# Two-layer block with pooling, sliding-window and latent attention, gated merge and feed-forward

A Trainium2 kernel in raw Bass, and a series of changes to it. Each change is traced through the code, then its result is given.

The kernel runs two identical layers, each engine except sync inside its own `Fori(0, DEPTH)` loop. The sync engine streams weight units through the four slots of `raw`; the scalar engine copies each into `WH`, the vector engine forms the remainder in `WL`, and the tensor engine sums three products per chunk. PSUM banks 4 to 7 rotate over dense tiles under `tile_full` and `tile_free`, while banks 0 to 3 hold norm statistics and then attention scores and transposes. Most statistics go from a `stat_one` matmul to `root`, which writes one of the two halves of `stdk`, and from there to `recip` and a multiply that raises `stat_applied`. Ordering between engines comes from counted semaphores, and inside the layer loops most targets are offset by the layer index.

## The inputs

The reference program's inputs, by name, type and shape:

~~~text
x_prompt: float32 [1, 256, 1024]
x_sample: float32 [1, 64, 1024]
cache_mla_latent: float32 [2, 1, 512, 256]
cache_mla_krope: float32 [2, 1, 512, 32]
cache_swa_k: float32 [2, 1, 128, 2, 64]
cache_swa_v: float32 [2, 1, 128, 2, 64]
state_pool: float32 [2, 1, 15, 512]
rel_bias: float32 [32, 8]
norm_mix: float32 [2, 1024]
w_in: float32 [2, 1024, 5024]
pool_w: float32 [2, 4, 128, 128]
pool_scale: float32 [2, 512]
swa_q_norm: float32 [2, 64]
swa_k_norm: float32 [2, 64]
swa_sink: float32 [2, 8]
mla_q_norm: float32 [2, 384]
mla_w_qup: float32 [2, 384, 768]
mla_kv_norm: float32 [2, 256]
mla_w_kvup: float32 [2, 256, 1024]
mla_qk_q_norm: float32 [2, 96]
mla_qk_k_norm: float32 [2, 96]
w_branch_pool: float32 [2, 512, 1024]
w_branch_swa: float32 [2, 512, 1024]
w_branch_mla: float32 [2, 512, 1024]
w_out: float32 [2, 1024, 1024]
norm_ffn: float32 [2, 1024]
w_gate_up: float32 [2, 1024, 5632]
w_down: float32 [2, 2816, 1024]
~~~

## The kernel

This version passes the check below. Parts that the changes do not touch are left out, as marked.

~~~python
import math
import concourse.bass as bass
import numpy as np
from concourse import mybir
F32 = mybir.dt.float32
F32R = mybir.dt.float32r
ALU = mybir.AluOpType
ACT = mybir.ActivationFunctionType
AX = mybir.AxisListType
ds = bass.ds
DEPTH, D, SEQ, DEC, PAST = 2, 1024, 256, 64, 512
T = SEQ + DEC
KC = D // 128
DFF = 2816
FC = DFF // 128
EPS = 1e-6
CHUNK, WINDOW, BAND = 64, 128, 192
MH, QK, NOPE, ROPE = 8, 96, 64, 32
NKEY = SEQ + DEC + PAST
KP = NKEY // 2
SK = (DEC + PAST) // 2
POOLS = (2, 4, 8, 16)
HIST = 15
FULLW = HIST + SEQ + HIST + DEC
MSCALE = 1.0 / math.sqrt(QK)
U_KV, U_KR, U_QL, U_KVK, U_KVV, U_POOL, U_SK, U_SV, U_SQ, U_PW, U_QUP, U_GATE, U_MERGE, U_OUT, U_FFN, U_DOWN = (
    0, 2, 3, 6, 7, 8, 12, 13, 14, 18, 19, 22, 38, 58, 66, 110)
NU = 132
RING = 4
LEAD = 3
T_KV, T_KR, T_QL, T_K, T_V, T_POOL, T_SK, T_SV, T_SQ, T_TV, T_PY, T_Q, T_ATT, T_MERGE, T_FFN = (
    0, 2, 3, 6, 14, 21, 25, 26, 27, 31, 33, 37, 45, 70, 102)
NT = 146
ITEMS = 9
GATES_OF = [2, 2, 2, 2, 2, 1, 1, 1, 1]
GATE0 = [2, 4, 6, 8, 10, 12, 13, 14, 15]
def gate_tile(g):
    if g < 2:
        return T_ATT + g
    i = max(k for k in range(ITEMS) if GATE0[k] <= g)
    return T_ATT + g + i
def item_tile(i):
    return T_ATT + GATE0[i] + GATES_OF[i] + i
N_KV, N_Q, N_SWK, N_SWQ, N_MQ, NNORM = 0, 3, 14, 19, 23, 31
NSTAT = NNORM + 2
def n_k(h, j):
    return (1 if h == 0 else 2 + 2 * h if h < 6 else 3 + 2 * h) + j
C_MIX, C_FFN, C_PS, C_SWQ, C_SWK, C_MQ, C_MKV, C_GQ, C_GK, C_SINK, NPAR = 0, 8, 16, 20, 21, 22, 25, 27, 28, 29, 33
K_ONES, K_BLK, K_ID, K_TAB, K_COR, K_EPS, K_ROW, K_NEG, NCST = 0, 128, 256, 384, 704, 768, 770, 898, 962
VBLK = [(0, 128), (64, 128), (256, 128), (128, 64), (192, 64), (384, 64)]
SWA = [(0, 64, 0, None), (0, 128, 0, None), (0, 192, 0, 3), (64, 192, 1, 4), (256, 192, 2, 5)]
def trunk(nc, w_all, x_in, par_in, cst_in, rb_in, oh_in, lat_in, kr_in, swk_in, swv_in, hist_in,
          y_out, lat_out, kr_out, k_out, v_out, pool_out, scratch):
    base = [(nc.sbuf_base + 63) // 64 * 64]
    def at(name, shape, dt, offset):
        return nc.alloc_sbuf_tensor_at(name, shape, dt, offset=offset)
    def size(shape):
        return int(np.prod(shape[1:])) * 4
    def sb(name, shape, dt=F32):
        t = at(name, shape, dt, base[0])
        base[0] += (size(shape) + 31) // 32 * 32
        return t
    X = sb("X", [128, KC, T])
    AH = sb("AH", [128, KC, T], F32R)
    AL = sb("AL", [128, KC, T], F32R)
    raw = sb("raw", [128, RING, 1024])
    WH = sb("WH", [128, RING, 1024], F32R)
    WL = sb("WL", [128, RING, 1024], F32R)
# ... lines 69 to 77 left out
    SQ = at("SQ", [128, 4, T], F32, r0)
# ... lines 79 to 81 left out
    V = sb("V", [128, 7, 512])
    rq = base[0]
    Q = sb("Q", [96, MH, T])
# ... lines 85 to 93 left out
    BH = at("BH", [128, KC, T], F32R, r1)
    BL = at("BL", [128, KC, T], F32R, r1 + KC * T * 4)
# ... lines 96 to 101 left out
    G = sb("G", [128, 16, T])
# ... lines 103 to 127 left out
    stdk = at("stdk", [128, 2, KP], F32, o + 2 * KP * 4)
    o += 4 * KP * 4
    assert o <= nc.sbuf_usable_end and base[0] <= nc.sbuf_usable_end, (o, base[0], nc.sbuf_usable_end)
    fa = at("fa", [128, 2, T], F32, r2)
    fb = at("fb", [128, 2, T], F32, r2 + 2 * T * 4)
    fth = at("fth", [128, 2, T], F32, r2 + 4 * T * 4)
    fab = at("fab", [128, 2, T], F32, r2 + 6 * T * 4)
    fp = at("fp", [128, 2, T], F32, r2 + 8 * T * 4)
    rb = at("rb", [32, 8], F32, r2)
    onehot = at("onehot", [32, 256], F32, r2 + 64)
    brel = at("brel", [8, 256], F32, r2 + 2048)
    psum = nc.alloc_psum_tensor("psum", [128, 8, 512], F32)
    names = """x_in par_in rb_in x_ready h_high h_ready sq_ready sq_used rstd_ready
        cache_lat cache_kr cache_k cache_v cache_hist brel_mm brel_copied brel_out bias_in
        high_ready split_ready tile_full tile_free stat_full std_ready stat_applied
        sq_kv sq_q sq_k sq_swk sq_swq sq_mq ckv_cache_high ckv_high ckv_ready kr_ready kcopied
        win_ready d_ready d_high d_low cq_high cq_ready q_roped hist_zero qz_zero
        s_full s_sub p_ready p_norm pt_full pt_copied pt_copied_act yp_high ya_high gate_ready
        msum_ready m_high m_ready wo_full ab_ready th_ready fp_ready act_high act_ready down_full down_used
        out_lat out_rest y_done dve_step pool_step""".split()
    S = {n: nc.alloc_semaphore(n) for n in names}
    raw_ready = [nc.alloc_semaphore(f"raw_ready{i}") for i in range(RING)]
    class Sems:
        pass
    s = Sems()
    s.__dict__.update(S)
    DVE_STEPS, POOL_STEPS = 70, 18
    def tbank(t):
        return 4 + t % 4
    def col(c, l, rows=slice(0, 128), n=1):
        return par[rows, ds(l * NPAR + c, n)]
    ones = cst[:, K_ONES:K_ONES + 128]
    blk = cst[:, K_BLK:K_BLK + 128]
    ident = cst[:, K_ID:K_ID + 128]
    tab = cst[:, K_TAB:K_TAB + T]
    cor = cst[:, K_COR:K_COR + 64].rearrange("p (g c) -> p g c", g=4)
    eps = cst[:, K_EPS:K_EPS + 1]
    eps64 = cst[:, K_EPS + 1:K_EPS + 2]
# ... lines 166 to 179 left out
            t = T_MERGE + 8 * r + (q if q < 2 else 2 * q - 1)
        elif u >= U_GATE:
            t = gate_tile(u - U_GATE)
        elif u >= U_QUP:
            t = T_Q + (2, 5, 7)[u - U_QUP]
        elif u == U_PW:
            t = T_PY + 3
        elif u >= U_POOL:
            t = T_POOL + u - U_POOL
        else:
            t = T_V + 6 if u == U_KVV else T_K + 7 if u == U_KVK else u
        return s.tile_full, l * NT + t + 1
    block = nc.Block()
    block.__enter__()
    @block.sync
    def _(sp):
        sp.dma_start(X[:], x_in).then_inc(s.x_in, 16)
        sp.dma_start(par[:], par_in).then_inc(s.par_in, 16)
        sp.dma_start(cst[:], cst_in).then_inc(s.par_in, 16)
        for q in range(RING):
            sp.dma_start(raw[:, q, :], w_all[q]).then_inc(raw_ready[q], 16)
        with sp.Fori(1, DEPTH * NU // RING) as i:
            for q in range(RING):
                sp.wait_ge(s.split_ready, i * RING + (q - RING + 1))
                sp.dma_start(raw[:, q, :], w_all[ds(i * RING + q, 1)].rearrange("a p n -> (a p) n")) \
                    .then_inc(raw_ready[q], 16)
        for q in range(LEAD):
            sp.wait_ge(s.split_ready, DEPTH * NU - RING + q + 1)
            sp.dma_start(raw[:, q, :], w_all[DEPTH * NU + q]).then_inc(raw_ready[q], 16)
        for h in range(2):
            sp.wait_ge(s.x_ready, 16 * DEPTH + 4 * h + 4)
            sp.dma_start(y_out[:, 4 * h:4 * h + 4, :], X[:, 4 * h:4 * h + 4, :]).then_inc(s.y_done, 16)
        sp.wait_ge(s.y_done, 32)
        sp.wait_ge(s.out_lat, 16 * DEPTH)
        sp.wait_ge(s.out_rest, 7 * 16 * DEPTH)
    @block.tensor
    def _(pe):
        mm = nc.tensor.matmul
        def products(out, slot, c0, cols, high, low, first, last):
            mm(out, WH[:, slot, c0:c0 + cols], high, start=first, stop=False)
            mm(out, WH[:, slot, c0:c0 + cols], low, start=False, stop=False)
            return mm(out, WL[:, slot, c0:c0 + cols], high, start=False, stop=last)
        def open_tile(l, t):
            if t >= 4:
                pe.wait_ge(s.tile_free, l * NT + t - 3)
        def dense(l, u, t, chunk_waits=None, wait_value=None):
            open_tile(l, t)
            pe.wait_ge(s.split_ready, l * NU + u + 1)
            out = psum[:, tbank(t), 0:T]
            for k in range(KC):
                if chunk_waits is not None:
                    pe.wait_ge(chunk_waits, wait_value + k + 1)
                last = products(out, u % RING, k * 128, 128, AH[:, k, :], AL[:, k, :], k == 0, k == KC - 1)
            last.then_inc(s.tile_full, 1)
        def stat_bank(l, idx):
            if idx >= 4:
                pe.wait_ge(s.std_ready, l * NSTAT + idx - 3)
            return idx % 4
        def stat_one(l, n, sem, value, mat, rows, sq, width):
            b = stat_bank(l, n + 1)
            pe.wait_ge(sem, value)
            mm(psum[0:rows, b, 0:width], mat, sq, start=True, stop=True).then_inc(s.stat_full, 1)
        def stat_mix(l, which):
            b = stat_bank(l, 0 if which == 0 else NSTAT - 1)
            pe.wait_ge(s.sq_used, 16 * l + 8 * which + 8)
            mm(psum[:, b, 0:T], ones, ssum[:], start=True, stop=True).then_inc(s.stat_full, 1)
        def stat_k(l, h):
            for j in range(2):
                n = n_k(h, j)
                stat_one(l, n, s.sq_k, l * 16 + 2 * h + j + 1, ones[0:96, 0:96], 96, sqk[0:96, n % 2, :], KP)
        def scores(l, i):
            if i == 0:
                pe.wait_ge(s.std_ready, l * NSTAT + NSTAT - 1)
                pe.wait_ge(s.stat_applied, l * NNORM + N_SWQ + 4)
                pe.wait_ge(s.cache_k, 16 * l + 16)
            else:
                pe.wait_ge(s.pt_copied, l * ITEMS + i)
                if i > 5:
                    pe.wait_ge(s.pt_copied_act, l * 4 + i - 5)
            if i == 5:
                pe.wait_ge(s.stat_applied, l * NNORM + NNORM)
            if i < 5:
                k0, nk, _, _ = SWA[i]
                for t in range(4):
                    last = mm(psum[:, t // 2, (t % 2) * BAND:(t % 2) * BAND + nk], qz[:, t, i, :],
                              kT[:, k0:k0 + nk], start=True, stop=True)
                last.then_inc(s.s_full, 1)
                return
            for hq in range(2):
                h = 2 * (i - 5) + hq
                for b, c0, nk in ((0, 0, 128), (1, 128, 256)):
                    mm(psum[:, hq, c0:c0 + nk], Q[0:QK, h, b * 128:b * 128 + 128], Kt[0:QK, h, 0:nk],
                       start=True, stop=False)
                    mm(psum[:, hq, c0 + nk - 64:c0 + nk], row_first, row_neg, start=False, stop=True)
                for j in range(2):
                    last = mm(psum[hq * 64:hq * 64 + 64, 2 + j, 0:SK], Q[0:QK, h, SEQ:T],
                              Kt[0:QK, h, SEQ + j * SK:SEQ + (j + 1) * SK], start=True, stop=True)
            last.then_inc(s.s_full, 1)
        def turn(l, i):
            pe.wait_ge(s.p_norm, l * ITEMS + i + 1)
            tr = nc.tensor.transpose
            if i < 5:
                second = SWA[i][3]
                for t in range(4):
                    last = tr(psum[:, 0, t * 128:t * 128 + 128], Ps[:, t, 0:128], ident)
                if second is not None:
                    for t in range(4):
                        last = tr(psum[0:64, 1, t * 128:t * 128 + 128], Ps[:, t, 128:192], ident)
            else:
                for hq in range(2):
                    for b in range(3):
                        tr(psum[:, hq, b * 128:b * 128 + 128], Pm[:, hq * 384 + b * 128:hq * 384 + b * 128 + 128], ident)
                for kk in range(4):
                    tr(psum[:, 2, kk * 128:kk * 128 + 128], Pm[:, 768 + kk * 128:896 + kk * 128], ident)
                last = tr(psum[0:64, 3, 0:128], Pm[:, 1280:1344], ident)
            last.then_inc(s.pt_full, 1)
        def values(l, i):
            t = item_tile(i)
            open_tile(l, t)
            pe.wait_ge(s.pt_copied, l * ITEMS + i + 1)
            b = tbank(t)
            if i == 0:
                pe.wait_ge(s.tile_free, l * NT + T_TV + 2)
            if i < 5:
                _, _, first, second = SWA[i]
                for kv in range(2):
                    rows = slice(kv * 64, kv * 64 + 64)
                    out = psum[rows, b, 0:256].rearrange("p (t q) -> p t q", t=4)
                    p1 = PTs[:].rearrange("k (t a q) -> k a t q", t=4, a=2)[:, kv]
                    last = mm(out, Vs[:, first, rows], p1, start=True, stop=second is None)
                    if second is not None:
                        p2 = PTs2[0:64, :].rearrange("k (t a q) -> k a t q", t=4, a=2)[:, kv]
                        last = mm(out, Vs[0:64, second, kv * 64:kv * 64 + 64], p2, start=False, stop=True)
            else:
                pe.wait_ge(s.pt_copied_act, l * 4 + i - 4)
                for hq in range(2):
                    h = 2 * (i - 5) + hq
                    rows = slice(hq * 64, hq * 64 + 64)
                    mm(psum[rows, b, 0:256], V[:, 0, h * 64:h * 64 + 64], PTm[:, hq * 384:hq * 384 + 256],
                       start=True, stop=False)
                    mm(psum[rows, b, 128:256], V[:, 1, h * 64:h * 64 + 64], PTm[:, hq * 384 + 256:hq * 384 + 384],
                       start=False, stop=True)
                    for kk in range(5):
                        n = 128 if kk < 4 else 64
                        c = 768 + kk * 128 + hq * 64
                        last = mm(psum[rows, b, SEQ:T], V[0:n, 2 + kk, h * 64:h * 64 + 64], PTm[0:n, c:c + 64],
                                  start=kk == 0, stop=kk == 4)
            last.then_inc(s.tile_full, 1)
        def gate(l, g):
            dense(l, U_GATE + g, gate_tile(g))
        def ffn_pair(l, j, q0, first=False):
            for q in (q0, q0 + 1):
                t = T_FFN + q
                pe.wait_ge(s.tile_free, l * NT + j * 4 + (t - 3))
                pe.wait_ge(s.split_ready, l * NU + j * 4 + (U_FFN + q + 1))
                slot = (U_FFN + q) % RING
                for k in range(KC):
                    if first and q == 0:
                        pe.wait_ge(s.h_ready, 16 * l + 8 + k + 1)
                    last = products(psum[:, tbank(t), 0:T], slot, k * 128, 128, AH[:, k, :], AL[:, k, :],
                                    k == 0, k == KC - 1)
                last.then_inc(s.tile_full, 1)
                if first and q == 1:
                    stat_mix(l, 1)
        pe.wait_ge(s.rb_in, 32)
        mm(psum[0:8, 0, 0:256], rb[:], onehot[:], start=True, stop=True).then_inc(s.brel_mm, 1)
        pe.wait_ge(s.par_in, 32)
        pe.wait_ge(s.brel_copied, 1)
        with pe.Fori(0, DEPTH) as l:
# ... lines 349 to 372 left out
            for kb in range(7):
# ... lines 374 to 377 left out
                for c in range(2):
# ... lines 379 to 384 left out
                    last = mm(out, kh, wl, start=False, stop=c == 1)
                last.then_inc(s.tile_full, 1)
            for q in range(10):
                dense(l, U_POOL + q, T_POOL + q)
# ... lines 389 to 392 left out
                if q == 0:
                    b = stat_bank(l, N_Q + 1)
                    pe.wait_ge(s.sq_q, l + 1)
                    for m in range(3):
                        last = mm(psum[:, b, 0:T], ones, SQ[:, m, :], start=m == 0, stop=m == 2)
                    last.then_inc(s.stat_full, 1)
            pe.wait_ge(s.tile_free, l * NT + T_SV + 1)
            pe.wait_ge(s.cache_v, 16 * l + 16)
            for half in range(2):
                t = T_TV + half
                open_tile(l, t)
                for e in range(4 * half, 4 * half + 4 - 2 * half):
                    c0, n = VBLK[e]
                    n = min(128, 448 - c0)
                    last = nc.tensor.transpose(psum[0:n, tbank(t), (e % 4) * 128:(e % 4) * 128 + 128],
                                               vT[:, c0:c0 + n], ident)
                last.then_inc(s.tile_full, 1)
            for t in range(4):
                stat_one(l, N_SWQ + t, s.sq_swq, 4 * l + t + 1, blk, 128, SQ[:, t, :], T)
            pe.wait_ge(s.split_ready, l * NU + U_PW + 1)
            for g in range(4):
                t = T_PY + g
                open_tile(l, t)
                pe.wait_ge(s.d_low, 4 * l + g + 1)
                products(psum[:, tbank(t), 0:T], U_PW % RING, g * 128, 128, dH[:, g, :], dL[:, g, :], True, True) \
                    .then_inc(s.tile_full, 1)
            pe.wait_ge(s.cq_ready, 3 * l + 3)
            for h in range(MH):
                t = T_Q + h
                open_tile(l, t)
                pe.wait_ge(s.split_ready, l * NU + U_QUP + (3 * h + 2) // 8 + 1)
                for c in range(3):
                    e = 3 * h + c
                    last = products(psum[:, tbank(t), 0:T], (U_QUP + e // 8) % RING, (e % 8) * 128, 128,
                                    cqH[:, c, :], cqL[:, c, :], c == 0, c == 2)
                last.then_inc(s.tile_full, 1)
            for g in range(2):
                gate(l, g)
                for h in range(4 * g, 4 * g + 4):
# ... lines 432 to 441 left out
            for r in range(4):
# ... lines 443 to 447 left out
                for e in range(24):
# ... lines 449 to 452 left out
                    if e % 8 == 0:
                        pe.wait_ge(s.split_ready, l * NU + u + 1)
                    yh, yl, k0 = ys[(e // 4) % 3]
                    k = k0 + e % 4
# ... lines 457 to 493 left out
    def _(act):
        A = nc.scalar.activation
        def high(l, u):
            act.wait_ge(raw_ready[u % RING], (l * (NU // RING) + u // RING + 1) * 16)
            if u >= RING:
                act.wait_ge(*used(l, u - RING))
            nc.scalar.copy(WH[:, u % RING, :], raw[:, u % RING, :]).then_inc(s.high_ready, 1)
        def norm_chunk(l, which, k):
            act.wait_ge(s.x_ready, 16 * l + 8 * which + k + 1)
            A(AH[:, k, :], X[:, k, :], ACT.Copy, scale=col((C_MIX, C_FFN)[which] + k, l)).then_inc(s.h_high, 1)
            if k >= 4:
                act.wait_ge(s.sq_used, 16 * l + 8 * which + k - 3)
            A(SQ[:, k % 4, :], X[:, k, :], ACT.Square).then_inc(s.sq_ready, 1)
        def root(l, n, rows, width, count, e=eps):
            idx = n + 1
            act.wait_ge(s.stat_full, l * NSTAT + idx + 1)
            if n == 0:
                act.wait_ge(s.rstd_ready, 2 * l + 1)
            if n >= 2:
                act.wait_ge(s.stat_applied, l * NNORM + n - 1)
            A(stdk[0:rows, n % 2, 0:width], psum[0:rows, idx % 4, 0:width], ACT.Sqrt, scale=1.0 / count,
              bias=e[0:rows]).then_inc(s.std_ready, 1)
        def root_stream(l, which):
            idx = 0 if which == 0 else NSTAT - 1
            act.wait_ge(s.stat_full, l * NSTAT + idx + 1)
            A(stdk[:, 0, 0:T], psum[:, idx % 4, 0:T], ACT.Sqrt, scale=1.0 / D, bias=eps).then_inc(s.std_ready, 1)
        def gate_tanh(l, g):
            act.wait_ge(s.tile_free, l * NT + gate_tile(g) + 1)
            A(G[:, g, :], G[:, g, :], ACT.Tanh, scale=0.5).then_inc(s.gate_ready, 1)
# ... lines 523 to 534 left out
        def turned(l, i):
            act.wait_ge(s.pt_full, l * ITEMS + i + 1)
            nc.scalar.copy(PTm[:, 768:1280], psum[:, 2, :])
            nc.scalar.copy(PTm[0:64, 1280:1408], psum[0:64, 3, 0:128]).then_inc(s.pt_copied_act, 1)
        def branch_high(l, i):
            act.wait_ge(s.tile_full, l * NT + item_tile(i) + 1)
            if i < 5:
                out = yAH[:, 0:4, i * 64:i * 64 + 64]
                src = psum[:, tbank(item_tile(i)), 0:256].rearrange("p (t q) -> p t q", t=4)
            else:
                out, src = yAH[:, i - 1, :], psum[:, tbank(item_tile(i)), 0:T]
            nc.scalar.copy(out, src).then_inc(s.ya_high, 1)
# ... lines 547 to 578 left out
        with act.Fori(0, DEPTH) as l:
# ... lines 580 to 609 left out
            for q in range(10):
# ... lines 611 to 619 left out
                if q == 5:
                    act.wait_ge(s.tile_free, l * NT + T_SK + 1)
                    A(SQ[:, 3, 0:SEQ], kT[:, 0:SEQ], ACT.Square)
                    A(SQ[:, 3, SEQ:T], kT[:, 384:448], ACT.Square).then_inc(s.sq_swk, 1)
                if q == 6:
                    root(l, N_SWK, 128, T, 64)
                    act.wait_ge(s.tile_free, l * NT + T_SV + 1)
                    for e, c0 in ((0, SEQ), (1, HIST + SEQ + DEC)):
                        act.dma_start(pool_out[ds(l * 2 + e, 1)].rearrange("a p g n -> (a p) g n"),
                                      full[:, :, c0:c0 + HIST]).then_inc(s.out_rest, 16)
                    act.wait_ge(s.cache_v, 16 * l + 16)
                    for e, c0 in ((0, 128), (1, 320)):
                        act.dma_start(v_out[ds(l * 2 + e, 1)].rearrange("a p n -> (a p) n"),
                                      vT[:, c0:c0 + WINDOW]).then_inc(s.out_rest, 16)
                if q == 7:
                    act.wait_ge(s.stat_applied, l * NNORM + N_SWK + 1)
                    act.wait_ge(s.cache_k, 16 * l + 16)
                    for e, c0 in ((0, 128), (1, 320)):
                        act.dma_start(k_out[ds(l * 2 + e, 1)].rearrange("a p n -> (a p) n"),
                                      kT[:, c0:c0 + WINDOW]).then_inc(s.out_rest, 16)
                if q < 8:
                    for j in range(2):
# ... lines 642 to 644 left out
                if q == 1:
                    act.wait_ge(s.stat_applied, l * NNORM + N_Q + 1)
                    nc.scalar.copy(cqH[:], qlr[:]).then_inc(s.cq_high, 1)
                if 1 <= q < 5:
                    act.wait_ge(s.d_ready, 4 * l + q)
                    nc.scalar.copy(dH[:, q - 1, :], tR[:, (q - 1) % 3, :]).then_inc(s.d_high, 1)
                if q >= 7:
                    act.wait_ge(s.tile_free, l * NT + T_SQ + q - 6)
                    A(SQ[:, q - 7, :], qsr[:, q - 7, :], ACT.Square).then_inc(s.sq_swq, 1)
            act.wait_ge(s.tile_free, l * NT + T_SQ + 4)
            A(SQ[:, 3, :], qsr[:, 3, :], ACT.Square).then_inc(s.sq_swq, 1)
            high(l, U_PW + LEAD)
            for t in range(4):
                root(l, N_SWQ + t, 128, T, 1.0, eps64)
            for g in range(4):
                act.wait_ge(s.tile_full, l * NT + T_PY + g + 1)
                A(yPH[:, g, :], psum[:, tbank(T_PY + g), 0:T], ACT.Copy, scale=col(C_PS + g, l)).then_inc(s.yp_high, 1)
            for u in range(U_QUP, U_QUP + 3):
                high(l, u + LEAD)
            for g in range(2):
                high(l, U_GATE + g + LEAD)
                for h in range(4 * g, 4 * g + 4):
                    n = N_MQ + h
                    act.wait_ge(s.q_roped, 8 * l + h + 1)
                    if h % 4 >= 2:
                        root(l, n - 2, 96, T, QK)
                    A(sqk[0:96, n % 2, 0:T], Q[0:96, h, :], ACT.Square).then_inc(s.sq_mq, 1)
                root(l, N_MQ + 4 * g + 2, 96, T, QK)
                root(l, N_MQ + 4 * g + 3, 96, T, QK)
            gate_tanh(l, 0)
# ... lines 675 to 687 left out
            for r in range(4):
# ... lines 689 to 691 left out
                for q in range(2):
                    m = 2 * r + q
                    act.wait_ge(s.tile_free, l * NT + t0 + q + 1)
                    A(gm[:, q, :], gm[:, q, :], ACT.Tanh, scale=0.5).then_inc(s.gate_ready, 1)
                for q in range(3):
                    high(l, u0 + 2 + q + LEAD)
# ... lines 698 to 712 left out
    def _(dve):
        v = nc.vector
        TT, STT = v.tensor_tensor, v.scalar_tensor_tensor
        step = [0]
        def link(l, ins):
            ins.then_inc(s.dve_step, 1)
            step[0] += 1
            dve.wait_ge(s.dve_step, l * DVE_STEPS + step[0])
        def low(l, u):
            dve.wait_ge(s.high_ready, l * NU + u + 1)
            TT(WL[:, u % RING, :], raw[:, u % RING, :], WH[:, u % RING, :].bitcast(F32), ALU.subtract) \
                .then_inc(s.split_ready, 1)
        def full_tile(l, t):
            dve.wait_ge(s.tile_full, l * NT + t + 1)
            return psum[:, tbank(t), :]
        def scaled(l, t, out):
            p = full_tile(l, t)
            TT(out, p[:, 0:T], rstd[:], ALU.mult).then_inc(s.tile_free, 1)
        def norm_low(l, which, k):
            dve.wait_ge(s.h_high, 16 * l + 8 * which + k + 1)
            STT(AL[:, k, :], X[:, k, :], col((C_MIX, C_FFN)[which] + k, l), AH[:, k, :].bitcast(F32),
                ALU.mult, ALU.subtract).then_inc(s.h_ready, 1)
        def stream_rstd(l, which):
            dve.wait_ge(s.std_ready, l * NSTAT + (1 if which == 0 else NSTAT))
            v.reciprocal(rstd[:], stdk[:, 0, 0:T]).then_inc(s.rstd_ready, 1)
            dve.wait_ge(s.rstd_ready, 2 * l + which + 1)
        def recip(l, n, rows, width):
            dve.wait_ge(s.std_ready, l * NSTAT + n + 2)
            r = stdk[0:rows, n % 2, 0:width]
            link(l, v.reciprocal(r, r))
            return r
        def apply_k(l, h):
            for j in range(2):
                n = n_k(h, j)
                r = recip(l, n, 96, KP)
                k = Kt[0:96, h, j * KP:(j + 1) * KP]
                STT(k, k, col(C_GK, l, slice(0, 96)), r, ALU.mult, ALU.mult).then_inc(s.stat_applied, 1)
        def merged_low(l, m):
            dve.wait_ge(s.m_high, 8 * l + m + 1)
            STT(BL[:, m, :], msum[:, m % 2, :], 0.5, BH[:, m, :].bitcast(F32), ALU.mult, ALU.subtract) \
                .then_inc(s.m_ready, 1)
        def branch_low(l, i):
            t = item_tile(i)
            dve.wait_ge(s.ya_high, l * ITEMS + i + 1)
            if i < 5:
                yh, yl = yAH[:, 0:4, i * 64:i * 64 + 64], yAL[:, 0:4, i * 64:i * 64 + 64]
                src = psum[:, tbank(t), 0:256].rearrange("p (t q) -> p t q", t=4)
            else:
                yh, yl, src = yAH[:, i - 1, :], yAL[:, i - 1, :], psum[:, tbank(t), 0:T]
            TT(yl, src, yh.bitcast(F32), ALU.subtract).then_inc(s.tile_free, 1)
        def gate_out(l, g):
            p = full_tile(l, gate_tile(g))
            TT(G[:, g, :], p[:, 0:T], rstd[:], ALU.mult).then_inc(s.tile_free, 1)
        def softmax_start(l, i):
            dve.wait_ge(s.s_full, l * ITEMS + i + 1)
            if i < 5:
                nk = SWA[i][1]
                sink = col(C_SINK, l, n=4)
                P = Ps[:, :, 0:nk]
                for b in range(2):
                    ins = TT(Ps[:, 2 * b:2 * b + 2, 0:nk],
                             psum[:, b, 0:2 * BAND].rearrange("p (t k) -> p t k", t=2)[:, :, 0:nk],
                             bias[:, 2 * b:2 * b + 2, BAND - nk:BAND], ALU.add)
                link(l, ins)
                link(l, v.tensor_reduce(small[:, 0:4], P, AX.X, ALU.max))
                link(l, TT(small[:, 4:8], small[:, 0:4], sink, ALU.max))
                TT(small[:, 8:12], sink, small[:, 4:8], ALU.subtract)
                TT(P, P, small[:, 4:8, None].to_broadcast([128, 4, nk]), ALU.subtract).then_inc(s.s_sub, 1)
                return
            v.tensor_reduce(small[:, 0:2], psum[:, 0:2, 0:128], AX.X, ALU.max)
            v.tensor_reduce(small[:, 2:4], psum[:, 0:2, 128:384], AX.X, ALU.max)
            link(l, v.tensor_reduce(small[:, 4:5], psum[:, 2:4, 0:SK], AX.XY, ALU.max))
            v.tensor_scalar(small[:, 24:29], small[:, 0:5], -MSCALE, None, ALU.mult).then_inc(s.s_sub, 1)
        def softmax_end(l, i):
            dve.wait_ge(s.p_ready, l * ITEMS + i + 1)
            if i < 5:
                nk = SWA[i][1]
                P = Ps[:, :, 0:nk]
                if nk < 128:
                    v.memset(Ps[:, :, nk:128], 0.0)
                link(l, v.tensor_reduce(small[:, 16:20], P, AX.X, ALU.add))
                link(l, TT(small[:, 20:24], small[:, 16:20], small[:, 12:16], ALU.add))
                link(l, v.reciprocal(small[:, 20:24], small[:, 20:24]))
                TT(P, P, small[:, 20:24, None].to_broadcast([128, 4, nk]), ALU.mult).then_inc(s.p_norm, 1)
                return
            link(l, v.reciprocal(small[:, 16:21], small[:, 8:13]))
            for k, (p0, n) in enumerate(((0, 128), (384, 128), (128, 256), (512, 256), (768, 576))):
                ins = v.tensor_scalar(Pm[:, p0:p0 + n], Pm[:, p0:p0 + n], small[:, 16 + k:17 + k], None, ALU.mult)
            ins.then_inc(s.p_norm, 1)
        def turned(l, i):
            dve.wait_ge(s.pt_full, l * ITEMS + i + 1)
            if i < 5:
                ins = v.tensor_copy(PTs[:], psum[:, 0, :])
                if SWA[i][3] is not None:
                    ins = v.tensor_copy(PTs2[0:64, :], psum[0:64, 1, :])
            else:
                ins = v.tensor_copy(PTm[:, 0:768].rearrange("p (a n) -> p a n", a=2), psum[:, 0:2, 0:384])
            ins.then_inc(s.pt_copied, 1)
        def ffn_pair(l, j, q0, first=False):
            p = q0 // 2
            for q, out in ((q0, fa), (q0 + 1, fb)):
                u = U_FFN + q + LEAD
                dve.wait_ge(s.high_ready, l * NU + j * 4 + (u + 1))
                TT(WL[:, u % RING, :], raw[:, u % RING, :], WH[:, u % RING, :].bitcast(F32), ALU.subtract) \
                    .then_inc(s.split_ready, 1)
                if first and q == 0:
                    stream_rstd(l, 1)
                dve.wait_ge(s.tile_full, l * NT + j * 4 + (T_FFN + q + 1))
                TT(out[:, p, :], psum[:, tbank(T_FFN + q), 0:T], rstd[:], ALU.mult).then_inc(s.tile_free, 1)
            dve.wait_ge(s.ab_ready, l * FC + j * 2 + (p + 1))
            dve.wait_ge(s.th_ready, l * FC + j * 2 + (p + 1))
            STT(fp[:, p, :], fth[:, p, :], 1.0, fab[:, p, :], ALU.add, ALU.mult).then_inc(s.fp_ready, 1)
            dve.wait_ge(s.fp_ready, l * FC + j * 2 + (p + 1))
            dve.wait_ge(s.act_high, l * FC + j * 2 + (p + 1))
            STT(actL[:, ds(j * 2 + p, 1), :].rearrange("p a n -> p (a n)"), fp[:, p, :], 0.5,
                actH[:, ds(j * 2 + p, 1), :].rearrange("p a n -> p (a n)").bitcast(F32),
                ALU.mult, ALU.subtract).then_inc(s.act_ready, 1)
        dve.wait_ge(s.brel_mm, 1)
        v.tensor_copy(brel[:], psum[0:8, 0, 0:256]).then_inc(s.brel_copied, 1)
        dve.wait_ge(s.x_in, 16)
        dve.wait_ge(s.par_in, 32)
        for k in range(KC):
            v.tensor_copy(X[:, k, :], X[:, k, :]).then_inc(s.x_ready, 1)
        for u in range(LEAD):
            dve.wait_ge(s.high_ready, u + 1)
            TT(WL[:, u, :], raw[:, u, :], WH[:, u, :].bitcast(F32), ALU.subtract).then_inc(s.split_ready, 1)
        with dve.Fori(0, DEPTH) as l:
            step[0] = 0
# ... lines 841 to 930 left out
            low(l, U_PW + LEAD)
            dve.wait_ge(s.qz_zero, l + 1)
            for t in range(4):
                r = recip(l, N_SWQ + t, 128, T)
                for hq in range(2):
                    rows = slice(hq * 64, hq * 64 + 64)
                    ins = STT(qz[rows, t, :, hq * 64:hq * 64 + 64],
                              qsr[rows, t, :].rearrange("p (c q) -> p c q", c=5), col(C_SWQ, l, rows),
                              r[rows].rearrange("p (c q) -> p c q", c=5), ALU.mult, ALU.mult)
                ins.then_inc(s.stat_applied, 1)
            for g in range(4):
                dve.wait_ge(s.yp_high, 4 * l + g + 1)
                STT(yPL[:, g, :], psum[:, tbank(T_PY + g), 0:T], col(C_PS + g, l), yPH[:, g, :].bitcast(F32),
                    ALU.mult, ALU.subtract).then_inc(s.tile_free, 1)
            for h in range(MH):
# ... lines 946 to 949 left out
                if h > 0:
                    dve.wait_ge(s.q_roped, 8 * l + h)
                TT(tR[64:96, 0, :], p[64:96, 0:T], tab[64:96], ALU.mult)
                TT(tR[64:96, 1, :], p[96:128, 0:T], tab[96:128], ALU.mult).then_inc(s.tile_free, 1)
                dve.wait_ge(s.tile_free, l * NT + T_Q + h + 1)
                TT(Q[64:96, h, :], tR[64:96, 0, :], tR[64:96, 1, :], ALU.add).then_inc(s.q_roped, 1)
            dve.wait_ge(s.out_rest, 7 * 16 * (l + 1))
            for g in range(2):
                low(l, U_GATE + g + LEAD)
                for h in range(4 * g, 4 * g + 4):
                    r = recip(l, N_MQ + h, 96, T)
                    STT(Q[0:96, h, :], Q[0:96, h, :], col(C_GQ, l, slice(0, 96)), r, ALU.mult, ALU.mult) \
                        .then_inc(s.stat_applied, 1)
                gate_out(l, g)
            dve.wait_ge(s.bias_in, 128)
            dve.wait_ge(s.stat_applied, l * NNORM + NNORM)
            for i in range(ITEMS):
                softmax_start(l, i)
                low(l, U_GATE + GATE0[i] + LEAD)
                softmax_end(l, i)
                gate_out(l, GATE0[i])
                turned(l, i)
                if GATES_OF[i] == 2:
                    low(l, U_GATE + GATE0[i] + 1 + LEAD)
                    gate_out(l, GATE0[i] + 1)
                branch_low(l, i)
            for r in range(4):
                u0, t0 = U_MERGE + 5 * r, T_MERGE + 8 * r
# ... lines 978 to 982 left out
                for m2 in range(2):
# ... lines 984 to 986 left out
                    for b in range(3):
                        p = full_tile(l, t0 + 2 + 3 * m2 + b)
                        g = G[:, 8 * b + m, :] if b < 2 else gm[:, m2, :]
                        dve.wait_ge(s.gate_ready, 24 * l + (16 if b < 2 else 16 + m + 1))
                        STT(mt[:, m2, b, :], g, 1.0, p[:, 0:T], ALU.add, ALU.mult).then_inc(s.tile_free, 1)
                    if m2 == 1:
                        merged_low(l, m - 1)
            merged_low(l, 7)
            for m in range(KC):
                low(l, U_OUT + m + LEAD)
                dve.wait_ge(s.wo_full, 8 * l + m + 1)
                TT(X[:, m, :], psum[:, m % 4, 0:T], X[:, m, :], ALU.add).then_inc(s.x_ready, 1)
                dve.wait_ge(s.x_ready, 16 * l + 8 + m + 1)
                if m > 0:
                    norm_low(l, 1, m - 1)
# ... lines 1002 to 1016 left out
    def _(pool):
        g_ = nc.gpsimd
        step = [0]
        def link(l, ins):
            ins.then_inc(s.pool_step, 1)
            step[0] += 1
            pool.wait_ge(s.pool_step, l * POOL_STEPS + step[0])
        def sum_squares(l, which):
            c = 16 * l + 8 * which
            for k in range(1, KC):
                pool.wait_ge(s.sq_ready, c + k + 1)
                if k == 1:
                    g_.tensor_tensor(ssum[:], SQ[:, 0, :], SQ[:, 1, :], ALU.add).then_inc(s.sq_used, 2)
                else:
                    pool.wait_ge(s.sq_used, c + k)
                    g_.tensor_tensor(ssum[:], ssum[:], SQ[:, k % 4, :], ALU.add).then_inc(s.sq_used, 1)
        def ab(l, j, p):
            pool.wait_ge(s.tile_free, l * NT + j * 4 + (T_FFN + 2 * p + 2))
            g_.tensor_tensor(fab[:, p, :], fa[:, p, :], fb[:, p, :], ALU.mult).then_inc(s.ab_ready, 1)
        with pool.Fori(0, DEPTH) as l:
            step[0] = 0
            sum_squares(l, 0)
            g_.memset(full[:, :, 0:HIST], 0.0).then_inc(s.hist_zero, 1)
            g_.memset(qz[:], 0.0).then_inc(s.qz_zero, 1)
            pool.wait_ge(s.qz_zero, l + 1)
            pool.wait_ge(s.kr_ready, l + 1)
            pool.wait_ge(s.cache_kr, 16 * l + 16)
            one_row = cst[64:96, K_ONES:K_ONES + 1].to_broadcast([32, NKEY])
            for h in range(MH):
                g_.tensor_tensor(Kt[64:96, h, :], krT[64:96, :], one_row, ALU.mult).then_inc(s.kcopied, 1)
            pool.wait_ge(s.kcopied, 8 * l + 8)
            pool.wait_ge(s.hist_zero, l + 1)
            pool.wait_ge(s.cache_hist, 16 * l + 16)
            for g in range(4):
                pool.wait_ge(s.tile_free, l * NT + T_POOL + g + 1)
                if g >= 1:
                    pool.wait_ge(s.d_ready, 4 * l + g)
                src = full[:, g, :]
                for e in range(g + 1):
                    d = 1 << e
                    lo = (1 << (e + 1)) - 1
                    out = wsum[:, e % 2, :]
                    link(l, g_.tensor_tensor(out[:, lo:FULLW], src[:, lo:FULLW], src[:, lo - d:FULLW - d], ALU.add))
                    src = out
                g_.tensor_tensor(src[:, HIST:HIST + 16], src[:, HIST:HIST + 16], cor[:, g, :], ALU.mult) \
                    .then_inc(s.win_ready, 1)
            for m in range(KC):
                pool.wait_ge(s.tile_free, l * NT + T_MERGE + 8 * (m // 2) + 2 + 3 * (m % 2) + 3)
                link(l, g_.tensor_tensor(msum[:, m % 2, :], mt[:, m % 2, 0, :], mt[:, m % 2, 1, :], ALU.add))
                g_.tensor_tensor(msum[:, m % 2, :], msum[:, m % 2, :], mt[:, m % 2, 2, :], ALU.add) \
                    .then_inc(s.msum_ready, 1)
            sum_squares(l, 1)
            ab(l, 0, 0)
            ab(l, 0, 1)
            with pool.Fori(1, FC // 2) as j:
                ab(l, j, 0)
                ab(l, j, 1)
            assert step[0] == POOL_STEPS, ("POOL_STEPS", step[0])
    block.__exit__(None, None, None)
def kernel(x_prompt, x_sample, cache_mla_latent, cache_mla_krope, cache_swa_k, cache_swa_v,
           state_pool, rel_bias, norm_mix, w_in, pool_w, pool_scale, swa_q_norm, swa_k_norm,
           swa_sink, mla_q_norm, mla_w_qup, mla_kv_norm, mla_w_kvup, mla_qk_q_norm, mla_qk_k_norm,
           w_branch_pool, w_branch_swa, w_branch_mla, w_out, norm_ffn, w_gate_up, w_down):
    import concourse.bacc as bacc
    from concourse.bass_utils import run_bass_kernel_spmd
    a32 = lambda a: np.asarray(a, np.float32)
    def tiles(w):
        k, m = w.shape
        return w.reshape(k // 128, 128, m // 128, 128).transpose(2, 0, 1, 3)
    def units(ts):
        n = -(-len(ts) // 8)
        out = np.zeros((8 * n, 128, 128), np.float32)
        out[:len(ts)] = ts
        return out.reshape(n, 8, 128, 128).transpose(0, 2, 1, 3).reshape(n, 128, 1024)
    def by_m(w):
        return units(tiles(w).reshape(-1, 128, 128))
# ... lines 1093 to 1122 left out
    def cols(g):
        return a32(g).reshape(-1, 128).T
    par = np.zeros((128, DEPTH, NPAR), np.float32)
    for l in range(DEPTH):
# ... lines 1127 to 1129 left out
        par[:, l, C_SWQ] = np.tile(a32(swa_q_norm[l]), 2)
        par[:, l, C_SWK] = np.tile(a32(swa_k_norm[l]), 2)
# ... lines 1132 to 1178 left out
    args = [nc.dram_tensor(k, a.shape, F32, kind="ExternalInput").ap() for k, a in arrays.items()]
    args += [nc.dram_tensor(k, shape, F32, kind="ExternalOutput").ap() for k, shape in outs.items()]
    args.append(nc.dram_tensor("scratch", (8, 64 * 257), F32, kind="Internal").ap())
# ... lines 1182 to 1193 left out
~~~

## The check

Each version is built for the chip and then run in the instruction-level simulator with its race detector on. The run must end, and the outputs must be finite and agree with the reference within bounds. A version can fail by a data race (a PSUM bank conflict among them), a semaphore race, a deadlock, NaN or inf, wrong values, a read of memory that it has not written, or a refusal by the build. The simulator fills memory that was never written with NaN and refuses most reads of bytes that still belong to an earlier tile.

## Change 1, to the kernel above

~~~diff
--- before.py
+++ after.py
@@ -301,12 +301,13 @@
             if i == 0:
                 pe.wait_ge(s.tile_free, l * NT + T_TV + 2)
             if i < 5:
-                _, _, first, second = SWA[i]
+                _, nk, first, second = SWA[i]
+                n1 = min(nk, 128)
                 for kv in range(2):
-                    rows = slice(kv * 64, kv * 64 + 64)
+                    rows = slice(kv * 64, 128 if n1 == 64 else kv * 64 + 64)
                     out = psum[rows, b, 0:256].rearrange("p (t q) -> p t q", t=4)
-                    p1 = PTs[:].rearrange("k (t a q) -> k a t q", t=4, a=2)[:, kv]
-                    last = mm(out, Vs[:, first, rows], p1, start=True, stop=second is None)
+                    p1 = PTs[0:n1, :].rearrange("k (t a q) -> k a t q", t=4, a=2)[:, kv]
+                    last = mm(out, Vs[0:n1, first, rows], p1, start=True, stop=second is None)
                     if second is not None:
                         p2 = PTs2[0:64, :].rearrange("k (t a q) -> k a t q", t=4, a=2)[:, kv]
                         last = mm(out, Vs[0:64, second, kv * 64:kv * 64 + 64], p2, start=False, stop=True)
~~~

The first product in `values` now contracts over only the `n1` keys of the window, and where `n1` is 64 the `kv == 0` product writes all 128 partitions. Two things are to be checked: whether the `kv == 1` product replaces everything the wider product left in partitions 64 to 127, and whether the rows of `PTs` no longer read contributed only zero.

Only `SWA[0]` has nk = 64, so `n1` is 64 for item 0 and 128 for items 1 to 4, whose slices are unchanged. For item 0 the `kv == 0` product writes `psum[0:128, b, 0:256]`; partitions 64 to 127 receive the second head's values times the first head's probabilities. The `kv == 1` product writes `psum[64:128, b, 0:256]`, the same 256 columns, with `start=True`. The Trainium skill (PSUM — Partial Sum Buffer) states that such a matmul overwrites its outputs and that PSUM writes land in issue order. Every misplaced element is thus replaced, partitions 0 to 63 are untouched, and `tile_full` rises on the second product.

For item 0, `softmax_end` runs `v.memset(Ps[:, :, nk:128], 0.0)`, zeroing columns 64 to 127. `turn` waits for `p_norm`, which a later vector instruction raises, and transposes all of `Ps[:, t, 0:128]`. `turned` copies all 128 partitions, so rows 64 to 127 of `PTs` are zero. The contraction over `PTs[0:n1, :]` and `Vs[0:n1, first, rows]` omits only products with zero, and the sums stay the same.

Verdict: it passes the check.

Result: the version passed the check.

## Change 2, to the kernel above

~~~diff
--- before.py
+++ after.py
@@ -802,7 +802,8 @@
         def turned(l, i):
             dve.wait_ge(s.pt_full, l * ITEMS + i + 1)
             if i < 5:
-                ins = v.tensor_copy(PTs[:], psum[:, 0, :])
+                n1 = min(SWA[i][1], 128)
+                ins = v.tensor_copy(PTs[0:n1, :], psum[0:n1, 0, :])
                 if SWA[i][3] is not None:
                     ins = v.tensor_copy(PTs2[0:64, :], psum[0:64, 1, :])
             else:
~~~

In the vector engine's `turned`, the copy from PSUM into `PTs` now covers only the first `n1` partitions, which is 64 for the first item. Two things are to be checked: whether every row of `PTs` that `values` reads for that item holds written data that adds nothing wrong, and whether `pt_copied` still rises once per item, after its last copy.

For item 0, `SWA[0][1]` is 64, so `n1` is 64 and the copy writes `PTs[0:64, :]`. The reader is `values` on the tensor engine: `p1 = PTs[:].rearrange(...)` takes all 128 partitions, and `mm(out, Vs[:, first, rows], p1, ...)` contracts over 128 rows. The zeros that `softmax_end` puts in `Ps[:, :, nk:128]` do reach PSUM partitions 64 to 127 through `turn`, but the narrowed copy leaves them there.

Items run in the order 0 to 8, so the copies that fill all 128 rows come with items 1 to 4, after this read. In layer 0 the product for item 0 thus reads rows 64 to 127 of `PTs` before any copy has written them. The check refuses bytes that still belong to an earlier tile and fills bytes never written with NaN. A chip would multiply leftover bytes with rows 64 to 127 of `Vs`.

`ins` is rebound to the last copy and `ins.then_inc(s.pt_copied, 1)` still runs once per item. That count holds, yet it releases `values` onto a half-filled `PTs`.

Verdict: it reads memory that it has not written, or goes out of bounds.

Result: the version read memory that it had not written, or went out of bounds.

~~~text
RuntimeError: Attempt to read data for sbuf tensor PTs_87 (id: 44) accessed memory that's potentially conflicting with
  - stdk_102 (line 56, 
~~~

## Change 3, to the kernel above

~~~diff
--- before.py
+++ after.py
@@ -279,9 +279,10 @@
             pe.wait_ge(s.p_norm, l * ITEMS + i + 1)
             tr = nc.tensor.transpose
             if i < 5:
-                second = SWA[i][3]
+                _, nk, _, second = SWA[i]
+                n1 = min(nk, 128)
                 for t in range(4):
-                    last = tr(psum[:, 0, t * 128:t * 128 + 128], Ps[:, t, 0:128], ident)
+                    last = tr(psum[0:n1, 0, t * 128:t * 128 + 128], Ps[:, t, 0:n1], ident)
                 if second is not None:
                     for t in range(4):
                         last = tr(psum[0:64, 1, t * 128:t * 128 + 128], Ps[:, t, 128:192], ident)
~~~

For the sliding-window items, the first transposes in `turn` now take only `n1` columns of `Ps` and write only `n1` partitions of PSUM bank 0. Two things are to be checked: whether partitions 64 to 127 of that bank hold zeros when `turned` copies them into `PTs` for the first item, and whether the narrower transpose with the full `ident` gives the same first `n1` rows.

Item 0 has nk = 64, so `n1` is 64 and its four transposes write `psum[0:64, 0, 0:512]`. `turned` then runs `v.tensor_copy(PTs[:], psum[:, 0, :])`, which reads 128 partitions and all 512 columns. The zeros from `v.memset(Ps[:, :, nk:128], 0.0)` sit in `Ps` columns 64 to 127, which the narrowed transposes no longer take. Partitions 64 to 127 of bank 0 therefore keep what earlier matmuls left.

The scores of item 0 wrote columns 0 to 63 and 192 to 255 there, and the statistics in this bank are at most `KP` = 416 columns wide. In layer 0 columns 416 to 511 on those partitions got their data from the full transposes alone, so the vector engine's copy now reads PSUM that was never written. The columns that do hold data hold scores and sums instead of zeros, which `values` would multiply with rows 64 to 127 of `Vs`.

The narrower transpose contracts the 128 queries of `Ps[:, t, 0:64]` with the full `ident`, giving 64 rows by 128 columns equal to the former first 64 rows. That place holds; the copy is where the version breaks.

Verdict: it reads memory that it has not written, or goes out of bounds.

Result: the version read memory that it had not written, or went out of bounds.

~~~text
RuntimeError: Attempt to read data for psum tensor psum (id: 1) accessed memory that's partially uninitialized
~~~
